# A change to a kernel

A Trainium2 kernel in Tile. Each change is traced through the code before it is run; then its result is given, and at the end why.

## The inputs

From the reference program:

~~~python
D_MODEL = 1024
BATCH = 1
SEQ = 1024
DEPTH = 1
CHUNK = 64
Q_BLOCK = 128
SB_WIDTH = D_MODEL // 2
SB_HEAD_DIM = 64
SB_HEADS = SB_WIDTH // SB_HEAD_DIM
ML_WIDTH = D_MODEL - SB_WIDTH
ML_HEADS = 4
ML_HEAD_DIM = ML_WIDTH // ML_HEADS
MIX_WIDTH = SB_WIDTH + ML_WIDTH
CONV_WIDTH = 4
IN_SIZES = (SB_WIDTH, SB_WIDTH, SB_WIDTH, 2 * ML_WIDTH, ML_WIDTH, ML_WIDTH, ML_HEADS, ML_HEADS)
IN_WIDTH = 3 * SB_WIDTH + 4 * ML_WIDTH + 2 * ML_HEADS
PEER_HEADS = 8
PEER_NKEYS = 128
PEER_EXPERTS = PEER_NKEYS * PEER_NKEYS
PEER_TOPK = 16
PEER_QDIM = 256
PEER_HALF = PEER_QDIM // 2
PEER_TOKEN_BLOCK = 128
N_MOD = 6
EPS = 1e-6
kernel_name = "hybrid_stickbreak_mlstm_peer_adaln"
_drawn_inputs = setup_inputs
def setup_inputs(seed: int = 0) -> dict:
    key = jax.random.key(seed)
    ks = jax.random.split(key, 20)
    nrm = jax.random.normal
    D = D_MODEL
    return {
        "x": nrm(ks[0], (BATCH, SEQ, D), jnp.float32),
        "c": nrm(ks[1], (BATCH, D), jnp.float32),
        "w_ada": nrm(ks[2], (DEPTH, D, N_MOD * D), jnp.float32) * (0.5 * D ** -0.5),
        "b_ada": nrm(ks[3], (DEPTH, N_MOD * D), jnp.float32) * 0.02,
        "g_norm1": 1.0 + 0.02 * nrm(ks[4], (DEPTH, D), jnp.float32),
        "w_in": nrm(ks[5], (DEPTH, D, IN_WIDTH), jnp.float32) * D ** -0.5,
        "b_igate": 0.1 * nrm(ks[6], (DEPTH, ML_HEADS), jnp.float32),
        "b_fgate": 3.0 + 3.0 * jax.random.uniform(ks[7], (DEPTH, ML_HEADS), jnp.float32),
        "conv_w": nrm(ks[8], (DEPTH, CONV_WIDTH, 2 * ML_WIDTH), jnp.float32) * CONV_WIDTH ** -0.5,
        "g_q_sb": 1.0 + 0.02 * nrm(ks[9], (DEPTH, SB_HEAD_DIM), jnp.float32),
        "g_k_sb": 1.0 + 0.02 * nrm(ks[10], (DEPTH, SB_HEAD_DIM), jnp.float32),
        "g_out_sb": 1.0 + 0.02 * nrm(ks[11], (DEPTH, SB_HEADS, SB_HEAD_DIM), jnp.float32),
        "g_out_ml": 1.0 + 0.02 * nrm(ks[12], (DEPTH, ML_HEADS, ML_HEAD_DIM), jnp.float32),
        "w_out": nrm(ks[13], (DEPTH, MIX_WIDTH, D), jnp.float32) * MIX_WIDTH ** -0.5,
        "g_norm2": 1.0 + 0.02 * nrm(ks[14], (DEPTH, D), jnp.float32),
        "w_q_peer": nrm(ks[15], (DEPTH, D, PEER_HEADS * PEER_QDIM), jnp.float32) * D ** -0.5,
        "sub_keys": nrm(ks[16], (DEPTH, PEER_HEADS, 2, PEER_NKEYS, PEER_HALF), jnp.float32) * PEER_HALF ** -0.5,
        "expert_u": nrm(ks[17], (DEPTH, PEER_EXPERTS, D), jnp.float32) * D ** -0.5,
        "expert_v": nrm(ks[18], (DEPTH, PEER_EXPERTS, D), jnp.float32),
    }
def setup_inputs(seed=0):
    import zlib
    import numpy as np
    out = dict(_drawn_inputs(seed))
    spreads = {}
    factors = {'g_norm1': 4.454,
     'b_igate': 200.0,
     'g_q_sb': 7.626,
     'g_k_sb': 7.393,
     'g_out_sb': 50.415,
     'g_out_ml': 81.545,
     'g_norm2': 15.128}
    for name, (base, spread) in spreads.items():
        noise = np.random.default_rng([zlib.crc32(name.encode()), seed]).standard_normal(out[name].shape)
        drawn = base * np.exp(spread * noise) if base else spread * noise
        out[name] = __import__('jax').numpy.asarray(drawn.astype(out[name].dtype))
    for name, factor in factors.items():
        out[name] = (out[name] * factor).astype(out[name].dtype)
    return out
~~~

## The kernel

This version passes the check below. Parts that the changes do not touch are left out, as marked.

~~~python
from contextlib import ExitStack
from itertools import islice
import concourse.bass as bass
import concourse.tile as tile
from concourse import mybir
from concourse.masks import make_identity
F32 = mybir.dt.float32
F32R = mybir.dt.float32r
BF16 = mybir.dt.bfloat16
I32 = mybir.dt.int32
U32 = mybir.dt.uint32
AF = mybir.ActivationFunctionType
ALU = mybir.AluOpType
AX = mybir.AxisListType
P = 128
S = 1024
D = 1024
KB = D // P
H = 512
NT = S // P
ND = 640
TG = ND // P
NG = NT - TG
GRP = [(0, 320), (320, 320)]
SETS = [(0, 5), (5, 3)]
CUTS = [[(0, 384), (384, 256)], [(0, 384)]]
UNITS = [(0, 3), (3, 2), (5, 3)]
CW = 384
TB = 32
BB = 4
ACT_HOT = (1, 3, 5, 7)
NB = 128
GB = 2
EPS = 1e-6
NEG = -1e30
NSEL = 128
CNT = [16, 8, 5, 4, 3, 2, 2, 2] + [1] * 8
START = [sum(CNT[:r]) for r in range(17)]
NCAND = START[16]
def weave(*parts):
    live = [[g, 0, n] for g, n in parts]
    while live:
        x = min(live, key=lambda x: (x[1] + 0.5) / x[2])
        x[1] += 1
        if next(x[0], live) is live:
            live.remove(x)
def chain(*gs):
    for g in gs:
        yield from g
def run(g):
    for _ in g:
        pass
class Kernel:
    def __init__(self, ctx, tc, a, outs, dbg=None):
        self.ctx, self.tc, self.nc, self.a, self.outs, self.dbg = ctx, tc, tc.nc, a, outs, dbg
    def split(self, src, hi, lo, hi_eng="s", lo_eng="v"):
        nc = self.nc
        if hi_eng == "s":
            nc.scalar.copy(hi, src)
        else:
            nc.vector.tensor_copy(hi, src)
        e = nc.vector if lo_eng == "v" else nc.gpsimd
        e.tensor_sub(lo, src, hi.bitcast(F32))
    def mm3(self, out, sh, sl, mh, ml, start, stop, skip=False):
        mm = self.nc.tensor.matmul
        mm(out, sh, mh, start=start, stop=False, skip_group_check=skip)
        mm(out, sh, ml, start=False, stop=False, skip_group_check=skip)
        mm(out, sl, mh, start=False, stop=stop, skip_group_check=skip)
    def dump(self, name, ap, sl=None):
        if self.dbg and name in self.dbg:
            dst = self.dbg[name]
            self.nc.sync.dma_start(dst if sl is None else dst[sl], ap)
    def consts(self):
        nc, a = self.nc, self.a
        c = self.cp = self.ctx.enter_context(self.tc.tile_pool(name="const", bufs=1))
        self.ident = c.tile([P, P], F32, name="ident")
        make_identity(nc, self.ident)
        ones = self.ones = c.tile([P, P], F32, name="ones")
        nc.gpsimd.memset(ones, 1.0)
        self.ones_r = c.tile([P, P], F32R, name="ones_r")
        nc.vector.tensor_copy(self.ones_r, ones)
        tmp = c.tile([P, P], F32, name="tmpc")
        nc.gpsimd.affine_select(out=tmp, in_=ones, pattern=[[-1, P]], base=0, channel_multiplier=1,
                                compare_op=ALU.is_ge, fill=0.0)
        self.tri_r = c.tile([P, P], F32R, name="tri_r")
        nc.vector.tensor_copy(self.tri_r, tmp)
        self.cot_r = c.tile([P, P], F32R, name="cot_r")
# ... lines 88 to 90 left out
        self.neg_strict = c.tile([P, P], F32, name="neg_strict")
        nc.gpsimd.affine_select(out=self.neg_strict, in_=zeros, pattern=[[1, P]], base=-1, channel_multiplier=-1,
                                compare_op=ALU.is_ge, fill=NEG)
        self.neg_causal = c.tile([P, P], F32, name="neg_causal")
        nc.gpsimd.affine_select(out=self.neg_causal, in_=zeros, pattern=[[1, P]], base=0, channel_multiplier=-1,
                                compare_op=ALU.is_ge, fill=NEG)
        self.mean64 = c.tile([P, P], F32, name="mean64")
# ... lines 98 to 100 left out
        self.mean128 = c.tile([P, P], F32, name="mean128")
        nc.gpsimd.memset(self.mean128, 1.0 / 128)
        self.eps = c.tile([P, 1], F32, name="eps")
        nc.gpsimd.memset(self.eps, EPS)
        small = {}
        for n, shape in (("g1c", [P, KB]), ("g2c", [P, KB]), ("b_ada_c", [P, 48]), ("gq", [P, 1]), ("gk", [P, 1]),
                         ("gsb", [P, 4]), ("gml", [P, 4]), ("convT", [P, KB, 4]), ("bif", [P, 1])):
            t = c.tile(shape, F32, name=n)
# ... lines 109 to 112 left out
        self.starts = c.tile([P, 16], F32, name="starts")
        for r in range(16):
            nc.gpsimd.memset(self.starts[:, r : r + 1], float(START[r]))
        self.iota = c.tile([P, P], F32, name="iota")
        nc.gpsimd.iota(self.iota, pattern=[[1, P]], base=0, channel_multiplier=0, allow_small_or_imprecise_dtypes=True)
        self.rows = c.tile([P, 2, 16, 16], BF16, name="rows")
        nc.vector.tensor_copy(self.rows[:, 0], self.starts.unsqueeze(2).to_broadcast([P, 16, 16]))
        nc.vector.tensor_copy(self.rows[:, 1], self.iota[:, 0:16].unsqueeze(2).to_broadcast([P, 16, 16]))
        self.iota_b = c.tile([P, P, 4], BF16, name="iota_b")
        nc.vector.tensor_copy(self.iota_b, self.iota.unsqueeze(2).to_broadcast([P, P, 4]))
        self.mean1024 = c.tile([P, P], F32, name="mean1024")
        nc.gpsimd.memset(self.mean1024, 1.0 / D)
        self.mod = c.tile([P, 48], F32, name="mod")
        self.mod_q = c.tile([P, 2, 48], F32, name="mod_q")
        self.scol = c.tile([P, KB], F32, name="scol")
        self.scol2 = c.tile([P, KB], F32, name="scol2")
    def mod_part(self, pool, lo, hi):
        nc, a = self.nc, self.a
        n = D // 2
        for m in range(lo, hi):
            for q in range(2):
                qs = slice(q * n, (q + 1) * n)
                w = pool.tile([P, n], F32, tag="ada", name=f"wada{m}_{q}", bufs=1)
# ... lines 136 to 142 left out
    def mod_rest(self, pool):
        nc = self.nc
        yield from self.mod_part(pool, 16, 48)
        nc.vector.scalar_tensor_tensor(out=self.scol2, in0=self.mod[:, 32:40], scalar=1.0, in1=self.g2c, op0=ALU.add,
                                       op1=ALU.mult)
        nc.sync.dma_start(self.g2_d.rearrange("(i p) -> p i", p=P), self.mod[:, 40:48])
    def sigmoid(self, out, x, t, mul=False):
        nc = self.nc
        nc.scalar.activation(t, x, AF.Abs)
        nc.scalar.activation(t, t, AF.Exp, scale=-1.0)
        nc.scalar.activation(t, t, AF.Ln, bias=1.0)
        nc.vector.scalar_tensor_tensor(out=t, in0=x, scalar=0.0, in1=t, op0=ALU.min, op1=ALU.subtract)
        if mul:
            nc.scalar.activation(t, t, AF.Exp)
            nc.vector.scalar_tensor_tensor(out=out, in0=t, scalar=float(mul), in1=x, op0=ALU.mult, op1=ALU.mult)
        else:
            nc.scalar.activation(out, t, AF.Exp)
    def rsqrt_wide(self, ms, tag, n=H, pool=None):
        nc, w = self.nc, pool or self.wk
        y = w.tile([P, H], F32, tag="rw_y", name=f"rwy{tag}", bufs=2)[:, :n]
        nc.scalar.activation(y, ms, AF.Ln, bias=self.eps[:, 0:1])
        nc.scalar.activation(y, y, AF.Exp, scale=-0.5)
        t = w.tile([P, H], F32, tag="rw_t", name=f"rwt{tag}", bufs=1)[:, :n]
        nc.scalar.activation(t, y, AF.Square)
        nc.vector.scalar_tensor_tensor(out=t, in0=ms, scalar=self.eps[:, 0:1], in1=t, op0=ALU.add, op1=ALU.mult)
        nc.vector.tensor_scalar(out=t, in0=t, scalar1=-0.5, scalar2=1.5, op0=ALU.mult, op1=ALU.add)
        nc.vector.tensor_mul(y, y, t)
        return y
    def weights(self, src, name):
        w = self.wp
        wh = w.tile([P, KB, 128], F32R, tag="wh", name=f"wh{name}", bufs=2)
        wl = w.tile([P, KB, 128], F32R, tag="wl", name=f"wl{name}", bufs=2)
        for q in range(4):
            ks = slice(2 * q, 2 * q + 2)
            wf = w.tile([P, 2, 128], F32, tag="wf", name=f"wf{name}_{q}", bufs=3)
            self.nc.sync.dma_start(wf, src[:, ks])
            self.split(wf, wh[:, ks], wl[:, ks], "s", "g")
        return wh, wl
    def start(self, hp, st):
        nc, a, pp = self.nc, self.a, self.pp
        xs = st.tile([P, KB, S], F32, tag="xs", name="xs")
        self.hh = hp.tile([P, KB, S], F32R, tag="hh", name="hh")
        self.hl = hp.tile([P, KB, S], F32R, tag="hl", name="hl")
        for f in range(2):
            fs = slice(f * H, f * H + H)
            ms = pp.tile([P, H], F32, tag="z", name=f"msx{f}")
            for k in range(KB):
                nc.sync.dma_start(xs[:, k, fs], a["xT"][:, k, fs])
                sq = st.tile([P, H], F32, tag="sq", name=f"sqx{f}_{k}", bufs=3)
# ... lines 192 to 194 left out
            for k in range(KB):
                if not f:
                    for m in (k, 8 + k):
                        w = st.tile([P, D], F32, tag="ada", name=f"wada{m}", bufs=4)
# ... lines 199 to 209 left out
                u = st.tile([P, H], F32, tag="u", name=f"u{f}_{k}", bufs=3)
                nc.vector.scalar_tensor_tensor(out=u, in0=xs[:, k, fs], scalar=self.scol[:, k : k + 1], in1=r,
                                               op0=ALU.mult, op1=ALU.mult)
                self.shifted(u, self.mod[:, k : k + 1], self.hh[:, k, fs], self.hl[:, k, fs])
    def shifted(self, u, shift, hi, lo):
        nc = self.nc
        nc.scalar.activation(hi, u, AF.Identity, bias=shift)
        nc.vector.scalar_tensor_tensor(out=lo, in0=u, scalar=shift, in1=hi.bitcast(F32), op0=ALU.add,
                                       op1=ALU.subtract)
    def feat(self, nb, name):
        wh, wl = self.weights(self.a["w_in"][nb], name)
        for f in range(2):
            fs = slice(f * H, f * H + H)
            ps = self.pp.tile([P, H], F32, tag="mm", name=f"ip{name}_{f}")
            for k in range(KB):
                self.mm3(ps, wh[:, k], wl[:, k], self.hh[:, k, fs], self.hl[:, k, fs], k == 0, k == KB - 1)
            yield f, ps
    def parts(self, tag, name):
        w = self.wk
        return [w.tile([P, ND], F32R, tag=tag + x, name=f"{tag}{x}{name}", bufs=2) for x in "hl"]
    def keep(self, src, f, parts, kv, q):
        nc = self.nc
        n = min(H, ND - f * H)
        es = slice(f * H, f * H + n)
        if kv is not None:
            nc.sync.dma_start(kv[:, 4 * f : 4 * f + 4, 0], src.rearrange("p (i n) -> p i n", n=P))
        elif f:
            nc.sync.dma_start(q, src[:, n:])
        self.split(src[:, :n], parts[0][:, es], parts[1][:, es], "s", "g")
    def proj_sb(self, p):
        nc, w, pp = self.nc, self.wk, self.pp
        kv = []
        for isk in (1, 0):
            qk = self.parts("qk"[isk], f"s{p}")
            for f, ps in self.feat(isk * 4 + p, f"{'qk'[isk]}{p}"):
                nm = f"{'qk'[isk]}{p}_{f}"
                sq = w.tile([P, H], F32, tag="sq", name=f"sq{nm}", bufs=1)
                nc.scalar.activation(sq, ps, AF.Square)
                q = w.tile([P, H], F32, tag="kst", name=f"n{nm}", bufs=4)
                nc.scalar.copy(q, ps)
                ms = pp.tile([P, H], F32, tag="mm", name=f"ms{nm}")
                nc.tensor.matmul(ms, self.mean64, sq, start=True, stop=True)
                r = self.rsqrt_wide(ms, nm)
                g = self.gk if isk else self.gq
                nc.vector.scalar_tensor_tensor(out=q, in0=q, scalar=g[:, 0:1], in1=r, op0=ALU.mult, op1=ALU.mult)
                self.keep(q, f, qk, self.kvs_d[p] if isk else None, self.qs_d[p])
                yield
            kv += qk
        v = self.parts("v", f"s{p}")
        yield from self.proj_v(8 + p, f"v{p}", v, self.kvs_d[p])
        self.kv["s", p] = kv + [x.rearrange("p (i n) -> p i n", n=P) for x in v]
    def proj_v(self, nb, name, v, dst):
        nc, w = self.nc, self.wk
        for f, ps in self.feat(nb, name):
            t = w.tile([P, H], F32, tag="kst", name=f"{name}_{f}", bufs=4)
            nc.scalar.copy(t, ps)
            tp = self.pp.tile([P, H], F32, tag="mm", name=f"t{name}_{f}")
# ... lines 267 to 269 left out
            t = w.tile([P, H], F32, tag="kst", name=f"d{name}_{f}", bufs=4)
# ... lines 271 to 276 left out
    def proj_ml(self, h):
        nc, w = self.nc, self.wk
        kv = []
        for isk in (1, 0):
            b = 4 * isk + h
            tail = None
            hi, lo = self.parts("qk"[isk], f"m{h}")
            kv += [hi, lo]
            for f, ps in self.feat(12 + b, f"c{b}"):
                fs = slice(f * H, f * H + H)
                cr = w.tile([P, H + 3], F32, tag="cr", name=f"craw{b}_{f}", bufs=2)
# ... lines 288 to 293 left out
                ca = w.tile([P, H], F32, tag="kst", name=f"cacc{b}_{f}", bufs=4)
# ... lines 295 to 298 left out
                t = w.tile([P, H], F32, tag="kst", name=f"csig{b}_{f}", bufs=4)
                self.sigmoid(ca, ca, t, 128.0 ** -0.5 if isk else 1.0)
                self.keep(ca, f, (hi, lo), self.kvm_d[h] if isk else None, self.qm_d[h])
                yield
        v = self.parts("v", f"m{h}")
        yield from self.proj_v(20 + h, f"vm{h}", v, self.kvm_d[h])
        self.kv["m", h] = kv + [x.rearrange("p (i n) -> p i n", n=P) for x in v]
    def proj_o(self, h):
        nc, w = self.nc, self.wk
        for f, ps in self.feat(24 + h, f"o{h}"):
            o = w.tile([P, H], F32, tag="kst", name=f"o{h}_{f}", bufs=4)
            t = w.tile([P, H], F32, tag="kst", name=f"osig{h}_{f}", bufs=4)
            nc.scalar.copy(o, ps)
            self.sigmoid(o, o, t)
            nc.sync.dma_start(self.o_d[h][:, f * H : f * H + H], o)
            yield
    def gates(self):
        nc, w, pp, c = self.nc, self.wk, self.pp, self.cp
        sel = w.tile([4, 4, P], F32, tag="sq", name="sel", bufs=1)
# ... lines 318 to 320 left out
        gi = w.tile([4, S], F32, tag="gi", name="gi", bufs=1)
        lf = w.tile([4, S], F32, tag="lf", name="lf", bufs=1)
        al = w.tile([4, S], F32, tag="al", name="al", bufs=1)
        m = w.tile([4, S], F32, tag="gm", name="gm", bufs=1)
        for fh, ps in self.feat(28, "g"):
            fs = slice(H * fh, H * fh + H)
            nc.scalar.activation(gi[:, fs], ps[0:4], AF.Identity, bias=self.bif[0:4, 0:1])
            f = w.tile([36, H], F32, tag="W", name=f"gf{fh}", bufs=2)
            nc.scalar.activation(f[32:36], ps[32:36], AF.Identity, bias=self.bif[32:36, 0:1])
            fa = w.tile([36, H], F32, tag="L", name=f"gfa{fh}", bufs=3)
# ... lines 331 to 346 left out
        ups = pp.tile([P, H], F32, tag="z", name="ups")
        for i in range(NT):
            nc.tensor.transpose(ups[:, 4 * i : 4 * i + 4], gi[:, i * P : (i + 1) * P], self.ident[0:4, 0:4])
        self.ucol = c.tile([P, NT, 4], F32, name="ucol")
        nc.vector.tensor_copy(self.ucol, ups[:, 0 : 4 * NT].rearrange("p (i h) -> p i h", h=4))
        tps = pp.tile([P, H], F32, tag="z", name="tps")
        ends = w.tile([4, NT], F32, tag="gend", name="gend", bufs=1)
# ... lines 354 to 356 left out
        tot = c.tile([P, NT, 4], F32, name="tot")
        nc.vector.tensor_copy(tot, tps[:, 0 : 4 * NT].rearrange("p (h i) -> p i h", i=NT))
        self.bias = {}
        for T in range(1, NT):
            B = c.tile([P, T, 4], F32, name=f"B{T}")
# ... lines 362 to 367 left out
    def stick_step(self, c, j, k, q, v):
        nc, w, pp = self.nc, self.ak, self.pp
        mm = nc.tensor.matmul
        t0, width, q0, C, Y, name = c
        nb = (t0 + width) // P
        nm = f"{name}_{j}"
# ... lines 374 to 376 left out
        z = [pp.tile([P, H], F32, tag="z", name=f"z{nm}_{e}")[:, :n] for e in range(2)]
        ts = slice(q0 + off, q0 + width)
        for i, (kx, qx) in enumerate(((k[0], q[0]), (k[0], q[1]), (k[1], q[0]))):
            for e in range(2):
                r = slice(64 * e, 64 * e + 64)
                mm(z[e], kx[r], qx[r, ts], start=i == 0, stop=i == 2)
        new = lambda t, b, dt=F32: w.tile([P, 2, 256], dt, tag=t, name=f"{t}{nm}", bufs=b)[:, :, :n]
        zs, L = new("zs", 3), new("L", 3)
        for e in range(2):
            if diag:
                nc.vector.tensor_add(zs[:, e, 0:P], z[e][:, 0:P], self.neg_strict)
            if n > P or not diag:
                fs = slice(P if diag else 0, n)
                (nc.vector.tensor_copy if e else nc.scalar.copy)(zs[:, e, fs], z[e][:, fs])
# ... lines 391 to 394 left out
        Lh, Ll = new("Lh", 2, F32R), new("Ll", 2, F32R)
        self.split(L, Lh, Ll, "v", "g")
        Cl = C[:, :, off:]
        mm(Cl, self.tri_r, Lh, start=first, stop=False, skip_group_check=True)
        mm(Cl, self.tri_r, Ll, start=False, stop=True, skip_group_check=True)
        W = new("W", 2)
        nc.vector.tensor_sub(W, zs, Cl)
        if not last:
            mm(Cl, self.cot_r, Lh, start=False, stop=False, skip_group_check=True)
            mm(Cl, self.cot_r, Ll, start=False, stop=True, skip_group_check=True)
        nc.scalar.activation(W, W, AF.Exp)
        Wh, Wl = new("Wh", 2, F32R), new("Wl", 2, F32R)
        self.split(W, Wh, Wl, "v", "g")
        self.mm3(Y[:, :, off:], v[0], v[1], Wh, Wl, first, last, True)
    def stick(self, p, u):
        nc, w, pp = self.nc, self.ak, self.pp
        s0, n0 = SETS[u][0] * P, SETS[u][1] * P
        y = w.tile([P, n0], F32, tag="yo", name=f"ysb{p}_{u}", bufs=1)
        def open_(t0, n):
            C, Y = [pp.tile([P, 2, 256], F32, tag=t, name=f"{t}{p}_{t0}")[:, :, :n] for t in "Cy"]
            return t0, n, 0 if u else t0, C, Y, f"{p}_{t0}"
        def close(c):
            t0, n, _, _, Y, _ = c
            for e in range(2):
                es = slice(64 * e, 64 * e + 64)
                nc.scalar.copy(y[es, t0 - s0 : t0 - s0 + n], Y[es, e])
        if u:
            q = self.load_q(self.qs_d[p], f"s{p}")
            kv = self.stream(self.kvs_d[p], f"s{p}")
            cs = [list(open_(896, 128)), list(open_(640, 256))]
            cs[0][2] = 256
            for j in range(7, -1, -1):
                k, v = kv(j)
                for c in cs:
                    if j * P < c[0] + c[1]:
                        self.stick_step(c, j, k, q, v)
                        yield
            for c in cs:
                close(c)
        else:
            kh, kl, qh, ql, vh, vl = self.kv["s", p]
            def run_(cs):
                for t0, n in cs:
                    c = open_(t0, n)
                    for j in range((t0 + n) // P - 1, -1, -1):
                        js = slice(j * P, (j + 1) * P)
                        self.stick_step(c, j, (kh[:, js], kl[:, js]), (qh, ql), (vh[:, j], vl[:, j]))
                        yield
                    close(c)
            live = [run_([(512, 128)]), run_([(256, 256), (0, 256)])]
            while live:
                for g in list(live):
                    if next(g, live) is live:
                        live.remove(g)
                    else:
                        yield
        for c0, n in CUTS[u]:
            cs = slice(c0, c0 + n)
            yf = y[:, cs]
            sq = w.tile([P, H], F32, tag="sq", name=f"sqy{p}_{u}_{c0}", bufs=1)[:, :n]
            nc.scalar.activation(sq, yf, AF.Square)
            ms = pp.tile([P, H], F32, tag="z", name=f"msy{p}_{u}_{c0}")[:, :n]
            nc.tensor.matmul(ms, self.mean64, sq, start=True, stop=True)
            r = self.rsqrt_wide(ms, f"y{p}_{u}_{c0}", n, w)
            nc.vector.scalar_tensor_tensor(out=yf, in0=yf, scalar=self.gsb[:, p : p + 1], in1=r, op0=ALU.mult,
                                           op1=ALU.mult)
            self.dump("ysb", yf, (slice(p * P, (p + 1) * P), slice(s0 + c0, s0 + c0 + n)))
            nc.sync.dma_start(self.mix_d[u][p][:, cs], yf)
            yield
    def load_q(self, src, nm):
        nc, w = self.nc, self.ak
        n = S - ND
        raw = w.tile([P, n], F32, tag="qraw", name=f"qraw{nm}", bufs=1)
        nc.sync.dma_start(raw, src)
        hi, lo = [w.tile([P, n], F32R, tag=f"q{x}", name=f"q{x}r{nm}", bufs=2) for x in "hl"]
        self.split(raw, hi, lo, "s", "g")
        return hi, lo
    def stream(self, src, nm):
        nc, w = self.nc, self.ak
        got = {}
        def get(j):
            if j // 2 not in got:
                i = j // 2
                raw = w.tile([P, 2, 2, P], F32, tag="kvr", name=f"kvr{nm}_{i}", bufs=2)
                nc.sync.dma_start(raw, src[:, 2 * i : 2 * i + 2])
                got[i] = [w.tile([P, 2, 2, P], F32R, tag=f"kv{x}", name=f"kv{x}{nm}_{i}", bufs=2) for x in "hl"]
                self.split(raw, got[i][0], got[i][1], "s", "g")
            hi, lo = got[j // 2]
            return [(hi[:, j % 2, x], lo[:, j % 2, x]) for x in range(2)]
        return get
    def mlstm(self, h, u):
        nc, w, pp = self.nc, self.ak, self.pp
        f = u == 2
        if f:
            qh, ql = self.load_q(self.qm_d[h], f"m{h}")
            kv = self.stream(self.kvm_d[h], f"m{h}")
        else:
            kh, kl, qh, ql, vh, vl = self.kv["m", h]
            kv = lambda j: [(x[:, j * P : (j + 1) * P] for x in (kh, kl)), (x[:, j] for x in (vh, vl))]
        t0, n = UNITS[u][0] * P, UNITS[u][1] * P
        q0 = 0 if f else t0
        fs = slice(t0, t0 + n)
        nb = (t0 + n) // P
        nmh = f"m{h}_{u}"
        dmb = w.tile([P, CW], F32, tag="dmb", name=f"dmb{nmh}", bufs=2)[:, :n]
        nc.sync.dma_start(dmb, self.dm_d[h, fs].partition_broadcast(P))
        acc = "yCy"[u]
        N = pp.tile([P, H], F32, tag=acc, name=f"num{nmh}")[:, :n]
        dn = pp.tile([P, H], F32, tag=acc, name=f"den{nmh}")[:, :n]
        for j in range(nb):
            off = max(0, j * P - t0)
            live = slice(off, n)
            (kjh, kjl), (vjh, vjl) = kv(j)
            nm = f"{nmh}_{j}"
            first, last = j == 0, j == nb - 1
            Sx = pp.tile([P, H], F32, tag="z", name=f"S{nm}")
            self.mm3(Sx[:, live], kjh, kjl, qh[:, q0 + off : q0 + n], ql[:, q0 + off : q0 + n], True, True)
            Dm = w.tile([P, H], F32, tag="zs", name=f"D{nm}", bufs=3)
            for T in range(max(j, t0 // P), nb):
                sl = slice(T * P - t0, (T + 1) * P - t0)
                if T == j:
                    nc.vector.tensor_add(Dm[:, sl], dmb[:, sl], self.neg_causal)
                    nc.scalar.activation(Dm[:, sl], Dm[:, sl], AF.Exp, bias=self.ucol[:, j, h : h + 1])
                else:
                    nc.scalar.activation(Dm[:, sl], dmb[:, sl], AF.Exp, bias=self.bias[T][:, j, h : h + 1])
            Pm = w.tile([P, H], F32, tag="L", name=f"P{nm}", bufs=3)
            nc.vector.tensor_mul(Pm[:, live], Sx[:, live], Dm[:, live])
            ph = w.tile([P, H], F32R, tag="Lh", name=f"Ph{nm}", bufs=2)
            pl = w.tile([P, H], F32R, tag="Ll", name=f"Pl{nm}", bufs=2)
            self.split(Pm[:, live], ph[:, live], pl[:, live], "v", "g")
            self.mm3(N[:, live], vjh, vjl, ph[:, live], pl[:, live], first, last)
            nc.tensor.matmul(dn[:, live], self.ones_r, ph[:, live], start=first, stop=False)
            nc.tensor.matmul(dn[:, live], self.ones_r, pl[:, live], start=False, stop=last)
            yield
        enm = w.tile([P, H], F32, tag="Wh", name=f"enm{nmh}", bufs=2)[:, :n]
        nc.sync.dma_start(enm, self.enm_d[h, fs].partition_broadcast(P))
        d = w.tile([P, H], F32, tag="W", name=f"d{nmh}", bufs=2)[:, :n]
        nc.scalar.activation(d, dn, AF.Abs)
        nc.vector.tensor_max(d, d, enm)
        nc.scalar.activation(d, d, AF.Ln)
        nc.scalar.activation(d, d, AF.Exp, scale=-1.0)
        y = w.tile([P, H], F32, tag="Wl", name=f"yml{nmh}", bufs=2)[:, :n]
        nc.vector.tensor_mul(y, N, d)
        sq = w.tile([P, H], F32, tag="sq", name=f"sqm{nmh}", bufs=1)[:, :n]
        nc.scalar.activation(sq, y, AF.Square)
        ms = pp.tile([P, H], F32, tag="z", name=f"ms{nmh}")[:, :n]
        nc.tensor.matmul(ms, self.mean128, sq, start=True, stop=True)
        r = self.rsqrt_wide(ms, nmh, n, w)
        nc.vector.scalar_tensor_tensor(out=y, in0=y, scalar=self.gml[:, h : h + 1], in1=r, op0=ALU.mult, op1=ALU.mult)
        o = w.tile([P, H], F32, tag="Wh", name=f"or{nmh}", bufs=2)[:, :n]
        nc.sync.dma_start(o, self.o_d[h][:, fs])
        nc.vector.tensor_mul(y, y, o)
        self.dump("yml", y, (slice(h * P, (h + 1) * P), fs))
        nc.sync.dma_start(self.mix_d[f][4 + h][:, t0 - f * ND : t0 - f * ND + n], y)
        yield
    def out_proj(self, f):
        nc, a, w, pp = self.nc, self.a, self.wk, self.pp
        t0, n = SETS[f][0] * P, SETS[f][1] * P
        cuts = [(slice(c, c + m), slice(t0 + c, t0 + c + m), m) for c, m in CUTS[f]]
        big = lambda nm: [(self.wb if f else self.dh).tile([P, KB, n], F32R, tag=f"big{x}", name=f"{nm}{x}{f}", bufs=1)
                          for x in "hl"]
        mh, ml = big("m")
        for k in range(KB):
            for lo, gl, m in cuts:
                v = w.tile([P, CW], F32, tag="kst", name=f"mx{f}_{k}_{m}", bufs=4)[:, :m]
                nc.sync.dma_start(v, self.mix_d[f][k][:, lo])
                self.split(v, mh[:, k, lo], ml[:, k, lo], "s", "g")
        yield
        acc = w.tile([P, ND], F32, tag="acc", name=f"acc{f}", bufs=1)
        for i in range(KB):
            wh, wl = self.weights(a["w_out"][i], f"wo{f}_{i}")
            for c, (lo, gl, m) in enumerate(cuts):
                ps = pp.tile([P, H], F32, tag="mm", name=f"op{f}_{i}_{c}")[:, :m]
                for k in range(KB):
                    self.mm3(ps, wh[:, k], wl[:, k], mh[:, k, lo], ml[:, k, lo], k == 0, k == KB - 1)
                x1 = w.tile([P, CW], F32, tag="kst", name=f"xr{f}_{i}_{c}", bufs=4)[:, :m]
                nc.sync.dma_start(x1, a["xT"][:, i, gl])
                nc.vector.scalar_tensor_tensor(out=x1, in0=ps, scalar=self.mod[:, 16 + i : 17 + i], in1=x1,
                                               op0=ALU.mult, op1=ALU.add)
                nc.sync.dma_start(self.x1_d[i][:, gl], x1)
                self.dump("x1T", x1, (slice(i * P, (i + 1) * P), gl))
                if i:
                    sq = w.tile([P, CW], F32, tag="sq", name=f"sqh{f}_{i}_{c}", bufs=2)[:, :m]
                    nc.scalar.activation(sq, x1, AF.Square)
                    nc.gpsimd.tensor_add(acc[:, lo], acc[:, lo], sq)
                else:
                    nc.scalar.activation(acc[:, lo], x1, AF.Square)
                if f:
                    self.to_tokens(i, x1, self.x1t_d)
            yield
        r = []
        for c, (lo, gl, m) in enumerate(cuts):
            ms = pp.tile([P, H], F32, tag="mm", name=f"msh{f}_{c}")[:, :m]
            nc.tensor.matmul(ms, self.mean1024, acc[:, lo], start=True, stop=True)
            r.append(self.rsqrt_wide(ms, f"h{f}_{c}", m))
        hh, hl = big("h2")
        if not f:
            self.dhh, self.dhl = hh, hl
        for k in range(KB):
            for c, (lo, gl, m) in enumerate(cuts):
                u = w.tile([P, CW], F32, tag="kst", name=f"h2{f}_{k}_{c}", bufs=4)[:, :m]
                nc.sync.dma_start(u, self.x1_d[k][:, gl])
                nc.vector.scalar_tensor_tensor(out=u, in0=u, scalar=self.scol2[:, k : k + 1], in1=r[c], op0=ALU.mult,
                                               op1=ALU.mult)
                sh = self.mod[:, 24 + k : 25 + k]
                self.shifted(u, sh, hh[:, k, lo], hl[:, k, lo])
                if f:
                    nc.vector.tensor_scalar(out=u, in0=u, scalar1=sh, scalar2=None, op0=ALU.add)
                    self.to_tokens(k, u, self.h2_d)
            yield
        self.h2 = hh, hl
    def to_tokens(self, i, src, dst):
        nc, w = self.nc, self.wk
        nm = f"{dst[0].name}_{i}"
        tp = self.pp.tile([P, H], F32, tag="y", name=f"tp{nm}")
        tk = w.tile([P, CW], F32, tag="rq", name=f"tk{nm}", bufs=2)
        for q in range(NG):
            nc.tensor.transpose(tp[:, q * P : (q + 1) * P], src[:, q * P : (q + 1) * P], self.ident)
        nc.scalar.copy(tk, tp[:, 0 : NG * P])
        for q in range(NG):
            nc.sync.dma_start(dst[q][:, i * P : (i + 1) * P], tk[:, q * P : (q + 1) * P])
    def route(self, f):
        nc, a, w, pp = self.nc, self.a, self.wk, self.pp
        hh, hl = self.h2
        nt = SETS[f][1]
        top = w.tile([P, nt, 16, 16], F32, tag="top", name=f"top{f}", bufs=1)
        tix = w.tile([P, nt, 16, 16], U32, tag="tix", name=f"tix{f}", bufs=1)
        for hp in range(16):
            wh, wl = self.weights(a["w_q"][hp], f"wq{f}_{hp}")
            sk = w.tile([P, P], F32, tag="sk", name=f"sk{f}_{hp}", bufs=2)
            nc.sync.dma_start(sk, a["skT"][:, hp])
            for c, (c0, m) in enumerate(CUTS[f]):
                nm = f"{f}_{hp}_{c}"
                lo = slice(c0, c0 + m)
                ps = pp.tile([P, H], F32, tag="mm", name=f"pq{nm}")[:, :m]
                for k in range(KB):
                    self.mm3(ps, wh[:, k], wl[:, k], hh[:, k, lo], hl[:, k, lo], k == 0, k == KB - 1)
                q = w.tile([P, CW], F32, tag="rq", name=f"rq{nm}", bufs=2)[:, :m]
                nc.scalar.copy(q, ps)
                sc = pp.tile([P, H], F32, tag="mm", name=f"sc{nm}")
                for i in range(m // P):
                    ts = slice(i * P, (i + 1) * P)
                    nc.tensor.matmul(sc[:, ts], q[:, ts], sk, start=True, stop=True)
                for i in range(m // P):
                    s = sc[:, i * P : (i + 1) * P]
                    t, ix = top[:, c0 // P + i, hp], tix[:, c0 // P + i, hp]
                    nc.vector.max(out=t[:, 0:8], in_=s)
                    nc.vector.max_index(ix[:, 0:8], t[:, 0:8], s)
                    mr = w.tile([P, P], F32, tag="mr", name=f"mr{nm}_{i}", bufs=2)
                    nc.vector.match_replace(out=mr, in_to_replace=t[:, 0:8], in_values=s, imm_value=NEG)
                    nc.vector.max(out=t[:, 8:16], in_=mr)
                    nc.vector.max_index(ix[:, 8:16], t[:, 8:16], mr)
            yield
            if hp % 2:
                self.level2(f, hp // 2, top, tix)
                yield
    def level2(self, f, h, top, tix):
# ... lines 652 to 654 left out
        nm = f"{f}_{h}"
        new = lambda t, *shape, dt=F32: w.tile([P, nt, *shape], dt, tag=t, name=f"{t}{nm}", bufs=1)
# ... lines 657 to 672 left out
        for i in range(nt):
            v.max(out=bs[:, i, 0:8], in_=cand[:, i])
            v.max_index(bp[:, i, 0:8], bs[:, i, 0:8], cand[:, i])
            mr = w.tile([P, NCAND], F32, tag="mr2", name=f"mr2_{nm}_{i}", bufs=2)
# ... lines 677 to 681 left out
        X = new("X", 16)
# ... lines 683 to 703 left out
        else:
            v.tensor_copy(self.i2[:, :, h], e2)
            v.tensor_scalar(out=self.i1[:, :, h], in0=e1, scalar1=1.0 / 64, scalar2=None, op0=ALU.mult)
        g = self.gate[:, SETS[f][0] : SETS[f][0] + nt, h]
        v.tensor_tensor(out=g, in0=bs, in1=bs[:, :, 0:1].to_broadcast([P, nt, 16]), op=ALU.subtract)
# ... lines 709 to 713 left out
    def lookup(self, pos, row, op, val, out, nm):
        nc, v, w = self.nc, self.nc.vector, self.wk
        bc = [P, pos.shape[1], 16, 16]
        hit = w.tile(bc, BF16, tag="hit", name=f"hit{nm}_{row}", bufs=1)
        v.tensor_tensor(out=hit, in0=pos.unsqueeze(2).to_broadcast(bc),
                        in1=self.rows[:, row].unsqueeze(1).to_broadcast(bc), op=op)
        big = w.tile(bc, F32, tag="big", name=f"big{nm}_{row}", bufs=1)
        nc.gpsimd.tensor_tensor(out=big, in0=hit, in1=val.unsqueeze(3).to_broadcast(bc), op=ALU.mult)
        v.tensor_reduce(out=out, in_=big.rearrange("p t q k -> p t k q"), axis=AX.X, op=ALU.add)
    def gather(self, T):
        nc, a, g = self.nc, self.a, self.gp
        h2 = g.tile([P, D], F32, tag="gh2", name=f"gh2_{T}", bufs=1)
        nc.sync.dma_start(h2, self.h2_d[T - TG])
        idx = self.idx[:, T - TG].rearrange("p h k -> p (h k)")
        A = g.tile([P, NSEL], F32, tag="gA", name=f"gA{T}", bufs=2)
        for k in range(NSEL):
            u = g.tile([P, D], F32, tag="gu", name=f"gu{T}_{k}", bufs=4)
            nc.gpsimd.indirect_dma_start(out=u, out_offset=None, in_=a["U"],
                                         in_offset=bass.IndirectOffsetOnAxis(ap=idx[:, k : k + 1], axis=0))
            nc.vector.scalar_tensor_tensor(out=u, in0=u, scalar=1.0, in1=h2, op0=ALU.mult, op1=ALU.mult,
# ... lines 734 to 737 left out
        y = g.tile([P, D], F32, tag="gy", name=f"gy{T}", bufs=1)
        nc.vector.memset(y, 0.0)
        for k in range(NSEL):
            vv = g.tile([P, D], F32, tag="gu", name=f"gv{T}_{k}", bufs=4)
            nc.gpsimd.indirect_dma_start(out=vv, out_offset=None, in_=a["V"],
                                         in_offset=bass.IndirectOffsetOnAxis(ap=idx[:, k : k + 1], axis=0))
            nc.vector.scalar_tensor_tensor(out=y, in0=vv, scalar=A[:, k : k + 1], in1=y, op0=ALU.mult, op1=ALU.add)
            yield
        x1 = g.tile([P, D], F32, tag="gu", name=f"gx1_{T}", bufs=4)
        nc.sync.dma_start(x1, self.x1t_d[T - TG])
        g2 = g.tile([P, D], F32, tag="gu", name=f"g2_{T}", bufs=4)
# ... lines 749 to 752 left out
    def gathers(self):
        for T in range(TG, NT):
            yield from self.gather(T)
    def wbuild(self, T):
        nc, wb, pp = self.nc, self.wb, self.pp
        srcs = [x[:, T].rearrange("p h k -> p (h k)") for x in (self.i1, self.i2, self.gate)]
        tp = pp.tile([P, H], F32, tag="y", name=f"wtp{T}")
        for i, src in enumerate(srcs):
            nc.tensor.transpose(tp[:, i * P : (i + 1) * P], src, self.ident)
        i1 = wb.tile([P, P], BF16, tag="wi1", name=f"wi1_{T}")
        nc.vector.tensor_copy(i1, tp[:, 0:P])
        i2g = wb.tile([P, 2, P], F32, tag="wi2", name=f"wi2_{T}")
        nc.vector.tensor_copy(i2g, tp[:, P : 3 * P].rearrange("p (a b) -> p a b", b=P))
        i2n = wb.tile([P, P], F32, tag="wi3", name=f"wi3_{T}")
        nc.vector.tensor_scalar(out=i2n, in0=i2g[:, 0], scalar1=-1.0, scalar2=None, op0=ALU.mult)
        for hf in range(P // TB):
            st = wb.tile([P, P, TB], F32, tag="wst", name=f"wst{T}_{hf}", bufs=2)
            for q in range(TB // 4):
                ts = slice(TB * hf + 4 * q, TB * hf + 4 * q + 4)
                nm = f"{T}_{hf}_{q}"
                o1 = wb.tile([P, P, 4], BF16, tag="wo1", name=f"wo1_{nm}", bufs=4)
                nc.vector.tensor_tensor(out=o1, in0=self.iota_b, in1=i1[:, ts].unsqueeze(1).to_broadcast([P, P, 4]),
                                        op=ALU.is_equal)
                o2 = wb.tile([P, 4, P], F32, tag="wo2", name=f"wo2_{nm}", bufs=4)
# ... lines 777 to 783 left out
                m = wb.tile([P, P, 4], F32, tag="wm", name=f"wm_{nm}", bufs=4)
                nc.gpsimd.tensor_tensor(out=m, in0=o1, in1=i2g[:, 1, ts].unsqueeze(1).to_broadcast([P, P, 4]),
                                        op=ALU.mult)
                ps = pp.tile([P, 4, P], F32, tag="y", name=f"wps{nm}")
# ... lines 788 to 792 left out
    def dense(self, dn):
        nc, a, pp = self.nc, self.a, self.pp
        hh, hl = self.dhh, self.dhl
        y = dn.tile([P, KB, ND], F32, tag="dy", name="dy", bufs=1)
        held = []
        for b in range(NB):
            uf = dn.tile([P, KB, P], F32, tag="uf", name=f"uf{b}", bufs=2)
            nc.sync.dma_start(uf, a["UT"][b])
            uh = dn.tile([P, KB, P], F32R, tag="uh", name=f"uh{b}", bufs=2)
            ul = dn.tile([P, KB, P], F32R, tag="ul", name=f"ul{b}", bufs=2)
            self.split(uf, uh, ul, "s", "g")
            vf = dn.tile([P, D], F32, tag="vf", name=f"vf{b}", bufs=1)
            nc.sync.dma_start(vf, a["V"][b * P : (b + 1) * P, :])
            vh = dn.tile([P, D], F32R, tag="vh", name=f"vh{b}", bufs=GB + 1)
            vl = dn.tile([P, D], F32R, tag="vl", name=f"vl{b}", bufs=GB + 1)
            self.split(vf, vh, vl, "s", "g")
            if b % BB == 0:
                wt = dn.tile([P, ND // TB, BB, TB], F32, tag="dw", name=f"dw{b}", bufs=2)
                nc.sync.dma_start(wt, self.w_d[:, :, b : b + BB].rearrange("g i b t -> i g b t"))
            g = dn.tile([P, ND], F32, tag="dg", name=f"dg{b}", bufs=3)
            for ci, (c0, n) in enumerate(GRP):
                cs = slice(c0, c0 + n)
                ps = pp.tile([P, H], F32, tag="zC"[ci], name=f"da{b}_{ci}")[:, :n]
                for k in range(KB):
                    self.mm3(ps, uh[:, k], ul[:, k], hh[:, k, cs], hl[:, k, cs], k == 0, k == KB - 1)
                nc.scalar.activation(g[:, cs], ps, AF.Gelu)
            g3 = g.rearrange("p (g t) -> p g t", t=TB)
            nc.vector.tensor_mul(g3, g3, wt[:, :, b % BB])
            gh = dn.tile([P, ND], F32R, tag="dgh", name=f"dgh{b}", bufs=GB + 1)
            gl = dn.tile([P, ND], F32R, tag="dgl", name=f"dgl{b}", bufs=GB + 1)
            self.split(g, gh, gl)
            held.append((vh, vl, gh, gl))
            yield
            if len(held) > GB or b == NB - 1:
                self.dense_out(y, held, b <= GB)
                held = held[GB:]
                yield
        for i in range(KB):
            x1 = dn.tile([P, ND], F32, tag="dg", name=f"dx1_{i}", bufs=3)
            nc.sync.dma_start(x1, self.x1_d[i][:, 0:ND])
            nc.vector.scalar_tensor_tensor(out=x1, in0=y[:, i], scalar=self.mod[:, 40 + i : 41 + i], in1=x1,
                                           op0=ALU.mult, op1=ALU.add)
            nc.sync.dma_start(self.outs[1][i * P : (i + 1) * P, :], x1)
    def dense_out(self, y, held, first):
        nc = self.nc
        for i in range(KB):
            ds = slice(i * P, (i + 1) * P)
            for ci, (c0, n) in enumerate(GRP):
                cs = slice(c0, c0 + n)
                ps = self.pp.tile([P, H], F32, tag="mm" if ci else "y", name=f"dy{i}_{ci}")[:, :n]
                for q, (vh, vl, gh, gl) in enumerate(held[:GB]):
                    self.mm3(ps, vh[:, ds], vl[:, ds], gh[:, cs], gl[:, cs], q == 0, q == GB - 1)
                if first:
                    nc.vector.tensor_copy(y[:, i, cs], ps)
                else:
                    nc.vector.tensor_add(y[:, i, cs], y[:, i, cs], ps)
    def build(self):
        tc, nc, ctx, a = self.tc, self.nc, self.ctx, self.a
        self.consts()
        pool = lambda n, b, **kw: ctx.enter_context(tc.tile_pool(name=n, bufs=b, **kw))
        dr = pool("dr", 1, space=bass.MemoryType.DRAM)
        tiles = lambda nm, n, shape: [dr.tile(shape, F32, name=f"{nm}{i}") for i in range(n)]
        self.o_d, self.mix_d = tiles("o_d", 4, [P, S]), [tiles(f"mix_d{f}_", KB, [P, n * P]) for f, (_, n) in enumerate(SETS)]
        self.kvs_d, self.kvm_d = tiles("kvs_d", 4, [P, NT, 2, P]), tiles("kvm_d", 4, [P, NT, 2, P])
        self.qs_d, self.qm_d = tiles("qs_d", 4, [P, S - ND]), tiles("qm_d", 4, [P, S - ND])
        self.x1_d = tiles("x1_d", KB, [P, S])
        self.x1t_d, self.h2_d = tiles("x1t_d", NG, [P, D]), tiles("h2_d", NG, [P, D])
        self.dm_d, self.enm_d = dr.tile([4, S], F32, name="dm_d"), dr.tile([4, S], F32, name="enm_d")
        self.g2_d = dr.tile([D], F32, name="g2_d")
        self.w_d = dr.tile([ND // TB, P, NB, TB], F32, name="w_d")
        self.pp = pool("ps", 2, space=bass.MemoryType.PSUM)
        self.kv = {}
        with ExitStack() as st:
            open_ = lambda n: st.enter_context(tc.tile_pool(name=n, bufs=1))
            self.sc_row = open_("mp").tile([P, D], F32, tag="sc_row", name="sc_row")
            nc.sync.dma_start(self.sc_row, a["c"].partition_broadcast(P))
            nc.scalar.activation(self.sc_row, self.sc_row, AF.Silu)
            tables = nc.scalar.preload_act_table_set("natural_log_exp_and_others")
            tc.keep_in_program_order(tables)
            self.wp, hp = open_("wp"), open_("hp")
            with tc.tile_pool(name="st", bufs=1) as self.wk:
                self.start(hp, self.wk)
            self.wk = self.ak = open_("wk")
            self.gates()
            run(self.proj_sb(0))
            rest = self.mod_rest(self.wk)
            for h in range(4):
                weave((self.proj_ml(h), 6), (self.stick(h, 0), 13))
                units = [(self.mlstm(h, 1), 6), (self.mlstm(h, 0), 4)]
                if h < 3:
                    weave((chain(self.proj_o(h), self.proj_sb(h + 1)), 8), *units, (islice(rest, 11), 11))
                else:
                    weave((self.proj_o(h), 2), *units, (rest, 1))
        self.dh, sel = pool("dh", 1), pool("selp", 1)
        self.i1 = sel.tile([P, TG, 8, 16], F32, tag="i1", name="i1")
        self.i2 = sel.tile([P, TG, 8, 16], F32, tag="i2", name="i2")
        self.idx = sel.tile([P, NG, 8, 16], I32, tag="idx", name="idx")
        self.gate = sel.tile([P, NT, 8, 16], F32, tag="gate", name="gate")
        with tc.tile_pool(name="wk3", bufs=1) as self.wk:
            self.wp = self.wk
            with tc.tile_pool(name="ak3", bufs=1) as self.ak:
                weave((chain(self.out_proj(0), self.route(0)), 41),
                      (chain(*(g for h in range(4) for g in (self.stick(h, 1), self.mlstm(h, 2)))), 4 * 25))
            with tc.tile_pool(name="wb", bufs=1) as self.wb:
                weave((chain(self.out_proj(1), self.route(1)), 41), (chain(*map(self.wbuild, range(TG))), 32 * TG))
        self.gp = pool("gp", 1)
        with tc.tile_pool(name="dn", bufs=1) as dn:
            weave((self.dense(dn), 2 * NB), (self.gathers(), NG * 256))
OUTS = [((S - ND, D), "float32"), ((D, ND), "float32")]
def assemble(got):
    import numpy as np
    return np.concatenate([got[1].T, got[0]]).reshape(1, S, D)
def layouts(inputs):
    import numpy as np
    g = {k: np.asarray(v) for k, v in inputs.items()}
    x = g["x"][0]
    def col(v):
        return np.ascontiguousarray(v.reshape(-1, P).T)
    def blocks(w):
        k, n = w.shape
        return np.ascontiguousarray(w.reshape(k // P, P, n // P, P).transpose(2, 1, 0, 3))
    w_in = g["w_in"][0]
    pad = np.zeros((D, P), np.float32)
    pad[:, 0:4] = w_in[:, 3584:3588]
    pad[:, 32:36] = w_in[:, 3588:3592]
    bif = np.zeros((P, 1), np.float32)
    bif[0:4, 0] = g["b_igate"][0]
    bif[32:36, 0] = g["b_fgate"][0]
    two = lambda v: np.ascontiguousarray(np.concatenate([v, v]).reshape(P, 1))
    return {
        "x": np.ascontiguousarray(x),
        "xT": np.ascontiguousarray(x.T.reshape(KB, P, S).transpose(1, 0, 2)),
        "c": np.ascontiguousarray(g["c"][0]),
        "w_adaT": np.ascontiguousarray(g["w_ada"][0].T.reshape(48, P, D)),
        "b_ada_c": col(g["b_ada"][0]),
        "g1c": col(g["g_norm1"][0]),
        "g2c": col(g["g_norm2"][0]),
        "w_in": np.concatenate([blocks(w_in[:, :3584]), blocks(pad)]),
        "bif": bif,
        "convT": np.ascontiguousarray(g["conv_w"][0].T.reshape(KB, P, 4).transpose(1, 0, 2)),
        "gq": two(g["g_q_sb"][0]),
        "gk": two(g["g_k_sb"][0]),
        "gsb": col(g["g_out_sb"][0].reshape(-1)),
        "gml": col(g["g_out_ml"][0].reshape(-1)),
        "w_out": blocks(g["w_out"][0]),
        "w_q": blocks(g["w_q_peer"][0]),
        "skT": np.ascontiguousarray(g["sub_keys"][0].reshape(16, P, P).transpose(2, 0, 1)),
        "UT": np.ascontiguousarray(g["expert_u"][0].reshape(NB, P, KB, P).transpose(0, 3, 2, 1)),
        "U": np.ascontiguousarray(g["expert_u"][0]),
        "V": np.ascontiguousarray(g["expert_v"][0]),
    }
def kernel(**inputs):
    import concourse.bacc as bacc
    from concourse.bass_utils import run_bass_kernel_spmd
    nc = bacc.Bacc("TRN2", target_bir_lowering=False, num_devices=1)
    arrays = {f"in_{k}_dram": v for k, v in layouts(inputs).items()}
    a = {k[3:-5]: nc.dram_tensor(k, v.shape, F32, kind="ExternalInput").ap() for k, v in arrays.items()}
    outs = [nc.dram_tensor(f"out_{i}_dram", shape, F32, kind="ExternalOutput").ap() for i, (shape, _) in enumerate(OUTS)]
    with tile.TileContext(nc, schedule_with_timeline_sim=True) as tc, ExitStack() as ctx:
        Kernel(ctx, tc, a, outs).build()
    r = run_bass_kernel_spmd(nc, [arrays], core_ids=[0])
    return assemble([r.results[0][f"out_{i}_dram"] for i in range(len(OUTS))])
~~~

## The check

Each version is built for the chip and then run in the instruction-level simulator with its race detector on. The run must end, and the outputs must be finite and agree with the reference within bounds. A version can fail by a data race, a semaphore race, a deadlock, NaN or inf, wrong values, a read of memory that it has not written, or a refusal by the build. The simulator fills memory that was never written with NaN and refuses most reads of bytes that still belong to an earlier tile. Tile gives a tile its slot at its first write; tiles of one tag take their slots in the order in which the code first writes them, while other ready work may be reordered; a deadlock over slots is found when the kernel is built. The race detector takes semaphore waits and drains, with what follows from them, as order. Queue order serves between TensorE's matmuls and transposes, except in the row-tile case below; on another engine it does not order a compute instruction's write after an earlier compute instruction's read, whatever the distance. It also counts as data races, when nothing orders them, two engines on one PSUM bank and 32-partition quadrant, reads included; two matmuls from different row tiles of one tiling mode into one bank and quadrant; and two Pool instructions in which different Q7 cores both read or both write the same 16 partitions, the cores being counted from each operand's start partition. A wait on an engine's compute instruction covers its earlier compute instructions. Most reads of SBUF or PSUM bytes last written under another tensor's name are refused, padding included.

## Change 1, to the kernel above

~~~diff
--- before.py
+++ after.py
@@ -464,7 +464,7 @@
     def load_q(self, src, nm):
         nc, w = self.nc, self.ak
         n = S - ND
-        raw = w.tile([P, n], F32, tag="qraw", name=f"qraw{nm}", bufs=1)
+        raw = w.tile([P, n], F32, tag="kst", name=f"qraw{nm}", bufs=4)
         nc.sync.dma_start(raw, src)
         hi, lo = [w.tile([P, n], F32R, tag=f"q{x}", name=f"q{x}r{nm}", bufs=2) for x in "hl"]
         self.split(raw, hi, lo, "s", "g")
@@ -475,14 +475,14 @@
         def get(j):
             if j // 2 not in got:
                 i = j // 2
-                raw = w.tile([P, 2, 2, P], F32, tag="kvr", name=f"kvr{nm}_{i}", bufs=2)
+                raw = w.tile([P, 2, 2, P], F32, tag="kst", name=f"kvr{nm}_{i}", bufs=4)
                 nc.sync.dma_start(raw, src[:, 2 * i : 2 * i + 2])
-                got[i] = [w.tile([P, 2, 2, P], F32R, tag=f"kv{x}", name=f"kv{x}{nm}_{i}", bufs=2) for x in "hl"]
+                got[i] = [w.tile([P, 2, 2, P], F32R, tag=f"k{x}", name=f"kv{x}{nm}_{i}", bufs=2) for x in "hl"]
                 self.split(raw, got[i][0], got[i][1], "s", "g")
             hi, lo = got[j // 2]
             return [(hi[:, j % 2, x], lo[:, j % 2, x]) for x in range(2)]
         return get
-    def mlstm(self, h, u):
+    def mlstm(self, h, u, acc=None):
         nc, w, pp = self.nc, self.ak, self.pp
         f = u == 2
         if f:
@@ -498,7 +498,7 @@
         nmh = f"m{h}_{u}"
         dmb = w.tile([P, CW], F32, tag="dmb", name=f"dmb{nmh}", bufs=2)[:, :n]
         nc.sync.dma_start(dmb, self.dm_d[h, fs].partition_broadcast(P))
-        acc = "yCy"[u]
+        acc = acc or "yCy"[u]
         N = pp.tile([P, H], F32, tag=acc, name=f"num{nmh}")[:, :n]
         dn = pp.tile([P, H], F32, tag=acc, name=f"den{nmh}")[:, :n]
         for j in range(nb):
@@ -882,7 +882,8 @@
                 if h < 3:
                     weave((chain(self.proj_o(h), self.proj_sb(h + 1)), 8), *units, (islice(rest, 11), 11))
                 else:
-                    weave((self.proj_o(h), 2), *units, (rest, 1))
+                    run(rest)
+                    weave((chain(self.proj_o(h), self.mlstm(h, 1, "mm"), self.mlstm(h, 0, "mm")), 12), (self.stick(0, 1), 16))
         self.dh, sel = pool("dh", 1), pool("selp", 1)
         self.i1 = sel.tile([P, TG, 8, 16], F32, tag="i1", name="i1")
         self.i2 = sel.tile([P, TG, 8, 16], F32, tag="i2", name="i2")
@@ -892,7 +893,7 @@
             self.wp = self.wk
             with tc.tile_pool(name="ak3", bufs=1) as self.ak:
                 weave((chain(self.out_proj(0), self.route(0)), 41),
-                      (chain(*(g for h in range(4) for g in (self.stick(h, 1), self.mlstm(h, 2)))), 4 * 25))
+                      (chain(self.mlstm(0, 2), *(g for h in range(1, 4) for g in (self.stick(h, 1), self.mlstm(h, 2)))), 84))
             with tc.tile_pool(name="wb", bufs=1) as self.wb:
                 weave((chain(self.out_proj(1), self.route(1)), 41), (chain(*map(self.wbuild, range(TG))), 32 * TG))
         self.gp = pool("gp", 1)
~~~

### Trace

1. Hunks in order.
- `load_q`: `raw` moves from tag `qraw` (1 slot, 1536 bytes) to `kst` (4 slots).
- `stream`: `raw` moves from `kvr` (2 slots) to `kst` (4). The split halves move from `kvh`/`kvl` to `kh`/`kl` (2 each, 2048 bytes).
- `mlstm`: a parameter `acc` chooses the PSUM tag of `N` and `dn`.
- `build`, h = 3: `run(rest)`, then proj_o(3), mlstm(3,1,"mm") and mlstm(3,0,"mm") chained and woven with `stick(0, 1)`, all while `self.ak` is pool `wk`.
- `build`, second phase: the chain loses `stick(0, 1)`, and its weight goes from 100 to 84.

2. Weave weights. proj_o yields 2. mlstm(3,1) has t0 = 384, n = 256, nb = 5, so it yields 6. mlstm(3,0) has nb = 3, so it yields 4. The sum is 12. stick(0,1) makes one step at j = 7 (for the second context 896 < 896 is false), two at each of j = 6..0, and one output cut: 1 + 14 + 1 = 16. The second phase has mlstm(0,2) with 8 + 1 = 9, plus 3 × (16 + 9) = 75, which is 84. Weights only steer interleaving in any case. `run(rest)` drains whatever the three `islice(rest, 11)` left, so `scol2` and `g2_d` are written no later than before; an already exhausted generator makes it a no-op.

3. Are stick(0,1)'s sources written? `qs_d[0]` comes from `keep` with f = 1 in proj_sb(0), where `q` is `self.qs_d[p]`. The K half of `kvs_d[0]` comes from `keep` with f = 0 and f = 1, blocks 0–3 and 4–7. The V half is given to `proj_v` as `dst`; the store itself is in left-out lines. All of this is called in `run(self.proj_sb(0))`, long before. The only output is `self.mix_d[1][0]`, first read by out_proj(1). These are Tile DRAM tiles, so the dependencies are tracked; the move only makes the write earlier.

4. Tag `kh`, in code order: s0, m0, s1, m1, s2, m2, s3, m3, then stream blocks i = 3, 2, 1, 0. At the new weave, s3 has been read for the last time in stick(3,0), and m3 stays live until mlstm(3,0) ends.
- Block 3 takes the slot of s3.
- Block 2 is requested at j = 5. Block 3's readers are the steps at j = 7 and j = 6, all earlier in the code, so its slot comes free.
- Block 0, at j = 1, follows the readers of block 1 (j = 3, 2) likewise.

Could block 2 have to wait for m3, whose later readers sit behind stick's `zs` and `L` tiles in tag order? That would be a cycle if slots went by fixed rotation. Slots are taken from a pool of free ones at the first write, so block 3's release suffices. One slot beside m3 carries the whole stream, since both contexts use the same j before the next `kv(j)`. The same count holds for `kl`.

5. Tags `qh`/`ql`: s3 and m3 are the last two, and stick(0,1)'s pair takes the place of s3's, which is finished. It is the only extra long-lived pair, so two slots are enough. Context 896 has q0 = 256 and width 128, hence columns 256..384. Context 640 has q0 = 0 and width 256, hence 0..256. All lie in the 384 columns that `split` writes; the slot's remaining 256 columns are never read.

6. Tag `kst`, four slots. `qraw` is read only by its split; each `kvr` only by its split, whose destination was shown to free up from earlier steps. proj_o's `o` and `t` end within one trip. The opening order is stick first (0.5/16 < 0.5/12): `qraw`, block 3's `kvr`, then proj_o's tiles. No `kst` tile is held across a wait for something later in the code. Each staging tile is written whole by its DMA and read in just that shape.

7. PSUM. The pool has tags `z`, `mm`, `y`, `C` with two one-bank slots each, eight banks in all. stick(0,1) opens two `C` and two `y` tiles at once, which fills both tags; leaving mlstm on "yCy" would have met them. With "mm", `N` and `dn` fill `mm`. The other `mm` user, proj_o's `feat`, precedes mlstm in the chain, and mlstm(3,0) takes `mm` after mlstm(3,1) has read its pair in `tensor_mul(y, N, d)` and the `Abs` of `dn`. No third tile is wanted meanwhile: stick's and mlstm's `ms` and `Sx` use `z`, released inside a trip.

8. Accumulation bits. At j = 0 `off` is 0, so the `first` matmuls of `N` and `dn` cover all n columns: 256, then 384. Each has its own bank, so one group's start flag cannot clear the other's bits, which the Trainium skill's PSUM page gives as the hazard when groups share a bank and quadrant. Stick's two row tiles `r` still write two separate `z` tiles.

9. Interleaving stick with mlstm on shared `zs`, `L`, `Lh`, `Ll`, `W`, `Wh`, `Wl`, `sq`, `rw_y`, `rw_t`. Each such tile is made and consumed between two yields (stick_step partly left out). Tiles living across yields are `C`, `Y`, `N`, `dn`, the K/Q/V halves, `dmb` (two slots, two mlstm units) and `yo` (one slot; stick(3,0) is finished). Executing in code order therefore always proceeds, and tag order agrees with it.

10. Space. In `wk` every new tile uses an existing tag no larger than before: `kst` 2048 bytes, `kh` 2560, `qh` 2560, `yo` 2560. Growth is zero. In `ak3`, `qraw` + `kvr` = 1536 + 4096 = 5632 bytes become `kst` = 8192, while `kh`/`kl` equal the old `kvh`/`kvl`: growth 2560 bytes. A rough sum there (constants 10.5, `dh` 40, `selp` 10.5, `wk3` about 62, `ak3` about 66 KiB) is about 190 of 208 KiB, with level2's hidden tags estimated.

11. Operands and names. ScalarE and Pool still work on SBUF staging tiles in `split`; no Pool operand is in PSUM. `kvhs0_3` and `khs0` are different names, and `C0_896` differs from `C0_512`. Arithmetic and per-head weights are unchanged.

12. Weighing. No fault follows from the printed lines. The riskiest access is block 2's write to `kh` while m3 is live; it is closed by block 3's last readers at j = 6 preceding `kv(5)`, with slots given from the free ones. A slot deadlock is the remaining doubt, then space. The forecast is a pass.

Verdict before the run: it passes the check (chance of passing: 82 in 100).

### Result

The version passed the check.

## Why change 1 passed

A near version deadlocked:

~~~text
DeadlockException: Deadlock detected!
Tile kvhs0_2_5931 (needed by I-5933, InstTensorCopy from kernel.py::59) is waiting for a slot of tag 'kh' of pool 'wk' (bufs=2); all of that tag's slots are held by khm3_5083, kvhs0_3_5777.
Tile denm3_1_5818 (needed by I-5835, InstMatmult from kernel.py::526) is waiting for a slot of tag 'C' of pool 'ps' (bufs=2); all of that tag's slots are held by C0_896_5771, numm3_1_5817.
Tile osig3_1_6425 (needed by I-6427, InstActivation from kernel.py::151) is waiting for a slot of tag 'kst' of pool 'wk' (bufs=4); all of that tag's slots are held by kvrs0_0_6359, kvrs0_1_6180, kvrs0_2_5929, o3_1_6424.
[cut]
~~~

From that version to this one:

~~~diff
--- before.py
+++ after.py
@@ -483,5 +483,5 @@
             return [(hi[:, j % 2, x], lo[:, j % 2, x]) for x in range(2)]
         return get
-    def mlstm(self, h, u):
+    def mlstm(self, h, u, acc=None):
         nc, w, pp = self.nc, self.ak, self.pp
         f = u == 2
@@ -499,5 +499,5 @@
         dmb = w.tile([P, CW], F32, tag="dmb", name=f"dmb{nmh}", bufs=2)[:, :n]
         nc.sync.dma_start(dmb, self.dm_d[h, fs].partition_broadcast(P))
-        acc = "yCy"[u]
+        acc = acc or "yCy"[u]
         N = pp.tile([P, H], F32, tag=acc, name=f"num{nmh}")[:, :n]
         dn = pp.tile([P, H], F32, tag=acc, name=f"den{nmh}")[:, :n]
@@ -883,5 +883,6 @@
                     weave((chain(self.proj_o(h), self.proj_sb(h + 1)), 8), *units, (islice(rest, 11), 11))
                 else:
-                    weave((self.proj_o(h), 2), *units, (rest, 1), (self.stick(0, 1), 16))
+                    run(rest)
+                    weave((chain(self.proj_o(h), self.mlstm(h, 1, "mm"), self.mlstm(h, 0, "mm")), 12), (self.stick(0, 1), 16))
         self.dh, sel = pool("dh", 1), pool("selp", 1)
         self.i1 = sel.tile([P, TG, 8, 16], F32, tag="i1", name="i1")
~~~

The place most able to break is PSUM tag `C`, two slots. `stick(0, 1)` opens contexts 896 and 640 and uses both down to j = 0, so it needs both slots from j = 6, where context 640 first writes its tile. Here `mlstm(h, 1, "mm")` and `mlstm(h, 0, "mm")` put `N` and `dn` on `mm`, and `chain` lets proj_o finish with `mm` first, then one unit at a time.

In the near version `"yCy"[1]` gave mlstm(3,1) tag `C`. By the weights its first step (0.5/6) falls between stick's first (0.5/16) and second (1.5/16). The message shows the result: `C0_896_5771` and `numm3_1_5817` hold `C`, and `denm3_1_5818` waits. Stick's second C tile comes behind it in tag order, so context 640 cannot run, and `numm3_1_5817` stays because its unit cannot go on without `denm3_1_5818`. `kvhs0_2_5931` waits because `kvhs0_3_5777` still lacks its context-640 reader at j = 6 and `khm3_5083` its mlstm readers. Without block 2, context 896 cannot reach j = 0, so `C0_896_5771` is not released and the circle closes. The `kst` line is likely a consequence: three `kvr` tiles cannot be split.

The deciding rule is that first writes of one tag follow code order and a slot frees only after its tile's last access. Its first half comes from the check's text, its second from how Tile releases a tile after all its accesses; the holders come from the message. Chaining without "mm", or "mm" without chaining: not run.

On a chip. No chip run of this version is shown, and a pass in the simulator leaves that open.

The trace in hindsight. Step 7 decided it: stick's two `C` and two `y` tiles fill both tags, and "leaving mlstm on "yCy" would have met them". Step 4 gives the linked `kh` condition, block 3's readers at j = 7 and 6 before block 2. Step 12 ranks `kh` as riskiest, while the near run has `C` waiting as well.

Recounted: 12, 16 and 84 yields, eight banks, 5632 to 8192 bytes. Steps 3 and 9 touch left-out lines of `proj_v` and `stick_step`; step 10 estimates `level2`'s tags. The pass settles the doubts over slot deadlock and space in the build.

To carry over. When a generator is moved into a weave with others, count for each PSUM tag the tiles that stay open across yields against its slots, and check in first-write order that none waits on a tile that closes only later.
